# A change to a kernel

A Trainium2 kernel in raw Bass. Each change is traced through the code before it is run; then its result is given, and at the end why.

## The inputs

From the reference program:

~~~python
D_MODEL = 1024
BATCH = 1
SEQ = 512
DEPTH = 1
DEC_BATCH = 1
DEC_SEQ = 1024
PAST_LEN = 128
HEAD_DIM = 64
N_Q_A = 8
N_KV_A = 2
GROUP_A = N_Q_A // N_KV_A
N_HEADS_B = 8
WIDTH_A = N_Q_A * HEAD_DIM
WIDTH_B = N_HEADS_B * HEAD_DIM
MIX_WIDTH = WIDTH_A + WIDTH_B
KV_WIDTH_A = N_KV_A * HEAD_DIM
IN_PROJ_WIDTH = WIDTH_A + 2 * KV_WIDTH_A + 3 * WIDTH_B
Q_BLOCK = 128
GRID_W = 64
ROPE_AXIS_DIM = HEAD_DIM // 2
ROPE_THETA = 10000.0
NA_KH = 8
NA_KW = 16
D_FF = 2816
CONV_W = 3
PLE_DIM = 256
EPS = 1e-6
kernel_name = "hymba_gqa_natten_convffn_ple_encoder"
_drawn_inputs = setup_inputs
def setup_inputs(seed: int = 0) -> dict:
    key = jax.random.key(seed)
    ks = jax.random.split(key, 24)
    f32 = jnp.float32
    def nrm(k, shape, scale):
        return jax.random.normal(k, shape, f32) * scale
    def gain(k, shape):
        return 1.0 + 0.05 * jax.random.normal(k, shape, f32)
    return {
        "x_prompt": nrm(ks[0], (BATCH, SEQ, D_MODEL), 1.0),
        "x_sample": nrm(ks[1], (DEC_BATCH, DEC_SEQ, D_MODEL), 1.0),
        "p_prompt": nrm(ks[2], (DEPTH, BATCH, SEQ, PLE_DIM), 1.0),
        "p_sample": nrm(ks[3], (DEPTH, DEC_BATCH, DEC_SEQ, PLE_DIM), 1.0),
        "attn_norm": gain(ks[4], (DEPTH, D_MODEL)),
        "w_in": nrm(ks[5], (DEPTH, D_MODEL, IN_PROJ_WIDTH), D_MODEL ** -0.5),
        "q_norm_a": gain(ks[6], (DEPTH, HEAD_DIM)),
        "k_norm_a": gain(ks[7], (DEPTH, HEAD_DIM)),
        "rpb_b": nrm(ks[8], (DEPTH, N_HEADS_B, 2 * NA_KH - 1, 2 * NA_KW - 1), 0.1),
        "out_norm_a": gain(ks[9], (DEPTH, WIDTH_A)),
        "out_norm_b": gain(ks[10], (DEPTH, WIDTH_B)),
        "w_out": nrm(ks[11], (DEPTH, MIX_WIDTH, D_MODEL), MIX_WIDTH ** -0.5),
        "ffn_norm": gain(ks[12], (DEPTH, D_MODEL)),
        "w_up": nrm(ks[13], (DEPTH, D_MODEL, 2 * D_FF), D_MODEL ** -0.5),
        "conv_w": nrm(ks[14], (DEPTH, CONV_W, 2 * D_FF), CONV_W ** -0.5),
        "conv_b": nrm(ks[15], (DEPTH, 2 * D_FF), 0.02),
        "w_down": nrm(ks[16], (DEPTH, D_FF, D_MODEL), D_FF ** -0.5),
        "ple_norm": gain(ks[17], (DEPTH, D_MODEL)),
        "w_ple_gate": nrm(ks[18], (DEPTH, D_MODEL, D_MODEL), D_MODEL ** -0.5),
        "w_ple": nrm(ks[19], (DEPTH, PLE_DIM, D_MODEL), PLE_DIM ** -0.5),
        "final_norm": gain(ks[20], (D_MODEL,)),
    }
def setup_inputs(seed=0):
    import zlib
    import numpy as np
    out = dict(_drawn_inputs(seed))
    spreads = {}
    factors = {'conv_b': 4.965, 'ple_norm': 21.724}
    for name, (base, spread) in spreads.items():
        noise = np.random.default_rng([zlib.crc32(name.encode()), seed]).standard_normal(out[name].shape)
        drawn = base * np.exp(spread * noise) if base else spread * noise
        out[name] = __import__('jax').numpy.asarray(drawn.astype(out[name].dtype))
    for name, factor in factors.items():
        out[name] = (out[name] * factor).astype(out[name].dtype)
    return out
~~~

## The kernel

This version passes the check below. Parts that the changes do not touch are left out, as marked.

~~~python
from contextlib import ExitStack
import numpy as np
import concourse.bass as bass
from concourse import mybir
F32 = mybir.dt.float32
F32R = mybir.dt.float32r
ALU = mybir.AluOpType
ACT = mybir.ActivationFunctionType
AXX = mybir.AxisListType.X
P = 128
D = 1024
KT = D // P
TP, TS = 512, 1024
T = TP + TS
GT = 512
G = T // GT
DH = 64
# ... lines 18 to 20 left out
NJ = FF // P
PLE = 256
EPS = 1e-6
GRID = 64
NA_KH, NA_KW = 8, 16
# ... lines 26 to 29 left out
N_IN = 18
# ... lines 31 to 37 left out
NA_TILES = 5
# ... lines 39 to 43 left out
def window(kind, m):
    _, g, t, _ = item(m)
# ... lines 46 to 49 left out
    first = min(max(r - NA_KH // 2, 0), rows - NA_KH)
    base = 0 if g == 0 else TP
    last = min(max(r + 1 - NA_KH // 2, 0), rows - NA_KH)
    if last > first:
        return base + first * GRID, (NA_KH + 1) * GRID, "mid", 0
    return base + first * GRID, NA_KH * GRID, "edge", first - r + NA_KH - 2
# ... lines 56 to 60 left out
for _m in range(ITEMS):
    FILLS["T", _m] = _m + 1 + (_m > V1_AT)
NFILL = len(FILLS)
def build(nc, a):
    ctx = ExitStack()
    with ctx:
        def sem(name):
            return ctx.enter_context(nc.semaphore(name))
        base = ((nc.sbuf_base + 31) // 32) * 32
        KB = 1024
        class Region:
            def __init__(self, at):
                self.at = at
            def __call__(self, name, shape, dt=F32):
                h = nc.alloc_sbuf_tensor_at(name, [P] + list(shape), dt, offset=self.at)
                self.at += ((int(np.prod(shape)) * 4 + 31) // 32) * 32
                return h
        c = Region(base)
        misc = c("misc", [3 + NA_TILES])
        ones_d, ones_half, eps, qk_g = misc[:, 0:1], misc[:, 1:2], misc[:, 2:3], misc[:, 3:3 + NA_TILES]
        gains = c("gains", [4, KT])
        final_g = c("final_g", [KT])
        convw = c("convw", [2 * NJ, 3])
        convb = c("convb", [2 * NJ])
        tok_std = c("tok_std", [24])
        tok_r = c("tok_r", [24])
        rsum = c("rsum", [ITEMS])
        nmax = c("nmax", [ITEMS])
        rinv = c("rinv", [2, 4])
        ident = c("ident", [P])
        squares0 = c.at
        blk = c("blk", [P])
        perm = c("perm", [P])
        colmask = c("colmask", [GRID])
        gate_t = nc.alloc_sbuf_tensor_at("gate_t", [P, GT], F32, offset=squares0)
        assert c.at <= squares0 + 2 * KB, (c.at, squares0)
        B0 = squares0 + 2 * KB
        c = Region(B0)
        NH = c("NH", [KT, T], F32R)
        NL = c("NL", [KT, T], F32R)
        WH = c("WH", [2, D], F32R)
        WL = c("WL", [2, D], F32R)
        raw = c("raw", [2, D])
        H0 = c.at
        H = c("H", [KT, T])
        X0 = c.at
# ... lines 107 to 117 stand in the diff
        qsq = c("qsq", [2, GT])
        qstd = c("qstd", [2, GT])
        qn = c("qn", [2, GT])
        qt = c("qt", [2, GT])
        assert c.at <= END
        c = Region(B0)
        QS = [c(f"QS{s}", [T], F32R) for s in range(2)]
        KH = [c(f"KH{s}", [T], F32R) for s in range(2)]
        KL = [c(f"KL{s}", [T], F32R) for s in range(2)]
        VT = [c(f"VT{s}", [T // P, P], F32R) for s in range(2)]
        PTH = c("PTH", [2, TS // P, 2 * P], F32R)
        PTL = c("PTL", [2, TS // P, 2 * P], F32R)
        qraw = [c(f"qraw{s}", [T]) for s in range(2)]
        kraw = [c(f"kraw{s}", [T]) for s in range(2)]
        PR = c("PR", [2, TS])
        SC = c("SC", [2, 9 * GRID])
        TR = c("TR", [14, GRID])
        assert c.at <= H0, (c.at, H0)
        c = Region(X0)
        vraw = c("vraw", [T])
        acc_o = [c("acc_a", [T]), c("acc_b", [T])]
        sqo = c("sqo", [GT])
        osum = c("osum", [GT])
        TE = [c(f"TE{s}", [14, GRID]) for s in range(2)]
        TM = [c(f"TM{s}", [9, GRID]) for s in range(2)]
        assert c.at <= END, (c.at, END)
        c = Region(X0)
        rstd_h = c("rstd_h", [T])
        c = Region(X0 + 18 * KB)
        to = c("to", [2, 2, GT])
        sqh = c("sqh", [2, GT])
        assert c.at <= END
        c = Region(X0 + 6 * KB)
        u = c("u", [T])
        ca = c("ca", [T])
        cg = c("cg", [T])
        MH = c("MH", [T], F32R)
        ML = c("ML", [T], F32R)
        assert c.at <= END, (c.at, END)
        c = Region(X0 + 6 * KB)
        acc_h = c("acc_h", [T])
        PH = c("PH", [2, T], F32R)
        PL = c("PL", [2, T], F32R)
        sqd = nc.alloc_sbuf_tensor_at("sqd", [P, 2, GT], F32, offset=X0 + 12 * KB)
        ps = ctx.enter_context(nc.psum_tensor("ps", [P, 8, GT], F32))
        def flat(t):
            return t.rearrange("p a b -> p (a b)")
        def at_least(eng, s, v):
            if not isinstance(v, int) or v > 0:
                eng.wait_ge(s, v)
        def cols(g, n=GT):
            return slice(g * n, (g + 1) * n)
        c_ld = sem("c_ld")
        w_ld = [sem("w_ld0"), sem("w_ld1")]
        w_sc = sem("w_sc")
        w_hi = sem("w_hi")
        w_lo = sem("w_lo")
        w_done = sem("w_done")
        stage_end = [sem(f"stage_end{k}") for k in range(4)]
        stored = sem("stored")
        def end_stage(eng, k):
            eng.drain().then_inc(stage_end[k], 1)
            eng.wait_ge(stage_end[k], 5)
        def load_weight(sp, n, slot, wait=True):
            if wait:
                at_least(sp, w_lo, n - 1)
            src = a["w"][bass.ds(n, 1)].rearrange("a p n -> p (a n)")
            nc.sync.dma_start(raw[:, slot, :], src).then_inc(w_ld[slot], 16)
        def scale_weight(pool, n, slot, which, scaled):
            pool.wait_ge(w_ld[slot], landed(n, slot))
            v = raw[:, slot, :].rearrange("p (k n) -> p k n", k=KT)
            g = gains[:, which, :].unsqueeze(2).to_broadcast([P, KT, P])
            nc.gpsimd.tensor_tensor(v, v, g, ALU.mult).then_inc(w_sc, 1)
        def landed(n, slot):
            if isinstance(n, int):
                return 16 * (n // 2 + 1)
            return (n - slot) * 8 + 16
        def split_hi(act, n, slot, scaled):
            if scaled is None:
                act.wait_ge(w_ld[slot], landed(n, slot))
            else:
                act.wait_ge(w_sc, scaled)
            at_least(act, w_done, n - 1)
            nc.scalar.activation(WH[:, slot, :], raw[:, slot, :], ACT.Copy).then_inc(w_hi, 1)
        def split_lo(dve, n, slot):
            dve.wait_ge(w_hi, n + 1)
            nc.vector.tensor_tensor(WL[:, slot, :], raw[:, slot, :], WH[:, slot, :].bitcast(F32),
                                    ALU.subtract).then_inc(w_lo, 1)
        def three_pass(out, wh, wl, xh, xl, first, last):
            nc.tensor.matmul(out, wh, xh, start=first, stop=False)
            nc.tensor.matmul(out, wh, xl, start=False, stop=False)
            return nc.tensor.matmul(out, wl, xh, start=False, stop=last)
        def project(out, slot, g, ks=range(KT)):
            for k in ks:
                mm = three_pass(out, WH[:, slot, cols(k, P)], WL[:, slot, cols(k, P)],
                                NH[:, k, cols(g)], NL[:, k, cols(g)], k == ks[0], k == ks[-1])
            return mm
        st_mm, st_std, st_r, st_bc, st_ok = (sem(f"st_{x}") for x in ("mm", "std", "r", "bc", "ok"))
        def rms_sums(pe, parts, bank):
            j = 0
            for acc, ones, n in parts:
                for i in range(n):
                    mm = nc.tensor.matmul(ps[:, bank, j:j + 1], acc[:, cols(i, P)], ones[:, 0:1], start=True, stop=True)
                    j += 1
            mm.then_inc(st_mm, 1)
        def rms_std(act, call, n, bank):
            act.wait_ge(st_mm, call)
            nc.scalar.activation(tok_std[:, 0:n], ps[:, bank, 0:n], ACT.Sqrt, bias=eps[:, 0:1]).then_inc(st_std, 1)
        def rms_recip(dve, call, n):
            dve.wait_ge(st_std, call)
            nc.vector.reciprocal(tok_r[:, 0:n], tok_std[:, 0:n]).then_inc(st_r, 1)
        def rms_spread(pe, call, b, number, bank, free=None):
            pe.wait_ge(st_r, call)
            if free is not None:
                pe.wait_ge(st_ok, free)
            for j in range(4):
                col = tok_r[:, 4 * b + j:4 * b + j + 1].to_broadcast([P, P])
                mm = nc.tensor.transpose(ps[:, bank, cols(j, P)], col, ident[:, :])
            mm.then_inc(st_bc, 1)
        def rms_row(act, number, bank, dst):
            act.wait_ge(st_bc, number)
            nc.scalar.activation(dst, ps[:, bank, :], ACT.Copy).then_inc(st_ok, 1)
        x_ld = [sem(f"x_ld{k}") for k in range(KT)]
        x_sq, x_acc, x_hi, x_lo = (sem(f"x_{x}") for x in ("sq", "acc", "hi", "lo"))
        p_rdy = sem("p_rdy")
# ... lines 243 to 321 stand in the diff
                    pe.wait_ge(w_lo, n + 1)
                at_least(pe, b_ev if second else a_ev, (i - 1) * 3 + g + 1)
                signal_group(project(ps[:, 3 * second + g, :], second, g), g)
            def mean(i, g):
                pe.wait_ge(q_sq, i * 3 + g + 1)
                at_least(pe, q_std, i * 3 + g)
                nc.tensor.matmul(ps[:, 6, :], blk[:], qsq[:, g % 2, :], start=True, stop=True).then_inc(q_mean, 1)
            def rot(i, g):
# ... lines 330 to 371 stand in the diff
                nc.scalar.activation(qsq[:, g % 2, :], qs[:, g, :], ACT.Square).then_inc(q_sq, 1)
            def std(i, g):
                act.wait_ge(q_mean, i * 3 + g + 1)
# ... lines 375 to 421 stand in the diff
                dve.wait_ge(q_std, k + 1)
                nc.vector.reciprocal(qstd[:, g % 2, :], qstd[:, g % 2, :]).then_inc(q_rec, 1)
                dve.wait_ge(q_rec, k + 1)
                nc.vector.scalar_tensor_tensor(qn[:, g % 2, :], qs[:, g, :], qk_g[:, bass.ds(i, 1)], qstd[:, g % 2, :],
                                               ALU.mult, ALU.mult).then_inc(q_n, 1)
            def rotary(i, g):
                k = i * 3 + g
                tab = cols(max(g - 1, 0))
                dve.wait_ge(q_n, k + 1)
                at_least(dve, q_fin, k)
                nc.vector.tensor_tensor(qt[:, 0, :], qn[:, g % 2, :], rope_c[:, tab], ALU.mult).then_inc(q_part, 1)
                dve.wait_ge(q_rot, k + 1)
# ... lines 434 to 482 stand in the diff
                split_lo(dve, i * 2 + 2, 0)
                for g in range(G):
                    out_plain(i, g, 1)
            split_lo(dve, N_IN - 1, 1)
            for second in range(2):
                for g in range(G):
                    out_plain(BODIES - 1, g, second)
        q_ld, k_ld, v_ld, t_ld, q_hi, k_hi, q_lo, k_lo, tab = (
            [sem(f"{x}{s}") for s in range(2)] for x in ("q_ld", "k_ld", "v_ld", "t_ld", "q_hi", "k_hi", "q_lo", "k_lo", "tab"))
        zeroed, pe_passed, dve_passed = sem("zeroed"), sem("pe_passed"), sem("dve_passed")
        s_rdy, m_done, e_done = sem("s_rdy"), sem("m_done"), sem("e_done")
        t_rdy, t_hi, t_free = ([sem(f"{x}{b}") for b in range(2)] for x in ("t_rdy", "t_hi", "t_free"))
        ri_ok, r_rdy, pv_done, o_copy, o_sum, o_done, o_sq, o_acc = (
            sem(x) for x in ("ri_ok", "r_rdy", "pv_done", "o_copy", "o_sum", "o_done", "o_sq", "o_acc"))
        O_FREE = T_FREE = ACC_FREE_O = TAB_FREE = 1
        TBANK, PVBANK, RBANK = 4, 6, 7
        QROW = {"A": lambda i: (i, 4, 5), "B": lambda i: (i * 3 + 6, i * 3 + 7, i * 3 + 8)}
        def probs(m, w):
            return PR[:, m % 2, 0:w]
        def score_bank(m, w):
            return flat(ps[:, 2 * (m % 2):2 * (m % 2) + 2, :])[:, 0:w]
        def split_blocks(w):
            b = key_blocks(w)
            h = len(b) // 2
            return [b[:h] + b[2 * h:], b[h:2 * h]]
        def places(w):
            b0, b1 = split_blocks(w)
            return sorted((kb, kn, n) for n, (kb, kn) in enumerate(b0 + b1))
# ... lines 511 to 516 left out
        def turned_src(b, n):
            return ps[:, TBANK + b, 0:n * P].rearrange("p (a c) -> p a c", c=P)
        def value_src(b):
            return ps[:, TBANK + b, 0:6 * DH].rearrange("p (a c) -> p a c", c=DH)
# ... lines 521 to 526 left out
        def every_pair(eng, step):
# ... lines 528 to 531 left out
            for kind, p0, n, then in (("A", 0, NPAIR_A, "B"), ("B", NPAIR_A, NPAIR_B, None)):
                with eng.Fori(0, n - 1) as i:
# ... lines 534 to 568 left out
        def s2_pool(pool):
# ... lines 570 to 582 left out
            def body(half, p, last=False):
                pool.wait_ge(o_acc, p * 6 + ACC_FREE_O)
                keys_low(p, 1)
                for b in range(6):
# ... lines 587 to 597 left out
                    nc.gpsimd.tensor_tensor(v, v, sqo[rows, :], ALU.add).then_inc(o_acc, 1)
# ... lines 599 to 603 left out
        def s2_tensor(pe):
            def values(p, s):
                pe.wait_ge(v_ld[s], (p + 1) * 16)
                for b in range(2):
                    pe.wait_ge(t_free[b], fills(p, ("V", s)) - 1 + T_FREE)
                    pe.sem_inc(pe_passed, 1)
                    for j in range(6):
                        mm = nc.tensor.transpose(ps[:, TBANK + b, cols(j, DH)], vraw[cols(s, DH), cols(6 * b + j, P)],
                                                 ident[cols(s, DH), cols(s, DH)])
                    mm.then_inc(t_rdy[b], 1)
            def scores(kind, p, m):
                s, g, t, _ = item(m)
                k0, w, _, _ = window(kind, m)
# ... lines 617 to 620 left out
                for c0 in range(0, w, GT):
# ... lines 622 to 624 left out
                    mm = nc.tensor.matmul(out, q, KL[s][:, k0 + c0:k0 + c0 + n], start=False, stop=True)
                mm.then_inc(s_rdy, 1)
            def turn(kind, p, m):
                _, w, _, _ = window(kind, m)
                pe.wait_ge(e_done, p * ITEMS + m + 1)
                for b, blocks in enumerate(split_blocks(w)):
                    pe.wait_ge(t_free[b], fills(p, ("T", m)) - 1 + T_FREE)
                    for j, (kb, kn) in enumerate(blocks):
                        src = probs(m, w)[:, kb * P:kb * P + kn]
                        mm = nc.tensor.transpose(ps[0:kn, TBANK + b, cols(j, P)], src, ident[:, :])
                    mm.then_inc(t_rdy[b], 1)
            def norm_row(p, b):
                pe.wait_ge(ri_ok, p * 6 + b + 1)
                pe.wait_ge(o_done, p * 6 + b + O_FREE)
                for t in range(4):
                    mm = nc.tensor.transpose(ps[:, RBANK, cols(t, P)], rinv[:, b % 2, t:t + 1].to_broadcast([P, P]),
                                             ident[:, :])
                mm.then_inc(r_rdy, 1)
            def weigh(kind, p, b, m, queries):
                s = b // 3
                k0, w, _, _ = window(kind, m)
                at = (m % 4) * P
                pe.wait_ge(t_free[0], fills(p, ("T", m + queries // P - 1)) + T_FREE)
                pe.wait_ge(t_free[1], fills(p, ("T", m + queries // P - 1)) + T_FREE)
# ... lines 649 to 651 left out
                for kb, kn, n in todo:
                    for x in (PTH, PTL):
                        mm = nc.tensor.matmul(ps[:, PVBANK, at:at + queries], VT[s][0:kn, k0 // P + kb, :],
# ... lines 655 to 657 left out
            def weigh_step(kind, p, m):
                if kind == "A" and m % 2 == 1:
                    mm = weigh(kind, p, (m - 3) // 4, m - 3, 2 * P)
                    if m % 4 == 1:
                        mm.then_inc(pv_done, 1)
                if kind == "B" and m % 2 == 0:
                    weigh(kind, p, (m - 2) // 4, m - 2, P)
                    mm = weigh(kind, p, (m - 2) // 4, m - 1, P)
                    if m % 4 == 0:
                        mm.then_inc(pv_done, 1)
# ... lines 668 to 690 left out
        def s2_scalar(act):
# ... lines 692 to 703 left out
            def exps(kind, p, m):
                _, w, _, _ = window(kind, m)
# ... lines 706 to 709 left out
            def turned(kind, p, m, b):
                _, w, _, _ = window(kind, m)
                act.wait_ge(t_rdy[b], fills(p, ("T", m)))
                nc.scalar.activation(turned_dst(PTH, m, w, b), turned_src(b, len(split_blocks(w)[b])),
                                     ACT.Copy).then_inc(t_hi[b], 1)
            def out_copy(p, b):
# ... lines 716 to 718 left out
                nc.scalar.activation(osum[cols(s, DH), :], ps[DH:P, PVBANK, :], ACT.Copy).then_inc(o_copy, 1)
# ... lines 720 to 757 left out
        def s2_vector(dve):
# ... lines 759 to 763 left out
            def table(i, s, part):
                if part < 2:
# ... lines 766 to 769 left out
                    nc.vector.scalar_tensor_tensor(TE[s][:, rows, :], mirrored, -1.0, colmask[:].unsqueeze(1).to_broadcast([P, 7, GRID]),
                                                   ALU.mult, ALU.add).then_inc(tab[s], 1)
# ... lines 772 to 780 left out
            def row_max(kind, p, m):
                s, g, t, _ = item(m)
                _, w, which, r0 = window(kind, m)
# ... lines 784 to 796 left out
            def turned_low(kind, p, m, b):
                _, w, _, _ = window(kind, m)
                dve.wait_ge(t_hi[b], fills(p, ("T", m)))
# ... lines 800 to 804 left out
            def out(p, b):
# ... lines 806 to 808 left out
                nc.vector.tensor_tensor(osum[rows, :], ps[0:DH, PVBANK, :], osum[rows, :], ALU.add).then_inc(o_sum, 1)
# ... lines 810 to 812 left out
                nc.vector.tensor_tensor(dst, osum[rows, :], ps[rows, RBANK, :], ALU.mult).then_inc(o_done, 1)
# ... lines 814 to 856 left out
        oh_hi, oh_lo, r_free, r_t, r_s, h_up, h_sq, h_acc, acc_zero = (
            sem(x) for x in ("oh_hi", "oh_lo", "r_free", "r_t", "r_s", "h_up", "h_sq", "h_acc", "acc_zero"))
        o_rdy = sem("o_rdy")
# ... lines 860 to 868 left out
        def s3_pool(pool):
# ... lines 870 to 874 left out
            def body(i, last=False):
                for second in range(2):
                    if not last:
                        scale_weight(pool, i * 2 + (OUT0 + 2 + second), second, 1, None)
                    for g in range(G):
                        c = i * 6 + (3 * second + g)
                        pool.wait_ge(h_sq, c + 1)
                        pool.wait_ge(h_acc, c + 1)
                        nc.gpsimd.tensor_tensor(rstd_h[:, cols(g)], rstd_h[:, cols(g)], sqh[:, (3 * second + g) % 2, :],
                                                ALU.add).then_inc(h_acc, 1)
# ... lines 885 to 889 left out
        def s3_tensor(pe):
# ... lines 891 to 893 left out
            def body(i, first=False):
                for second in range(2):
                    n = i * 2 + (OUT0 + second)
                    pe.wait_ge(w_lo, n + 1)
                    for g in range(G):
                        c = i * 6 + (3 * second + g)
                        if first and second == 0:
                            pe.wait_ge(oh_lo, KT * (g + 1))
                        at_least(pe, r_free, (c - G) * 2 + 2)
                        project(ps[:, 2 * g, :], second, g, range(KT // 2))
                        mm = project(ps[:, 2 * g + 1, :], second, g, range(KT // 2, KT))
                        mm.then_inc(o_rdy if g < 2 else w_done, 1)
# ... lines 906 to 908 left out
        def s3_scalar(act):
            rms_std(act, G + 1, 24, 6)
            split_hi(act, OUT0, 0, OUT0 + 1)
            def split(g):
                for k in range(KT):
                    nc.scalar.activation(NH[:, k, cols(g)], H[:, k, cols(g)], ACT.Copy).then_inc(oh_hi, 1)
# ... lines 915 to 920 left out
            def body(i):
                for second in range(2):
                    n = i * 2 + (OUT0 + second)
                    split_hi(act, n + 1, 1 - second, n + 2)
                    for g in range(G):
                        c = i * 6 + (3 * second + g)
                        act.wait_ge(h_up, c + 1)
                        at_least(act, h_acc, c)
                        src = H[:, bass.ds(i * 2 + second, 1), cols(g)].rearrange("p a n -> p (a n)")
                        nc.scalar.activation(sqh[:, (3 * second + g) % 2, :], src, ACT.Square).then_inc(h_sq, 1)
# ... lines 931 to 933 left out
        def s3_vector(dve):
# ... lines 935 to 941 left out
            dve.wait_ge(st_ok, G + 6)
            def body(i, first=False):
                for second in range(2):
                    n = i * 2 + (OUT0 + second)
                    split_lo(dve, n + 1, 1 - second)
                    for g in range(G):
# ... lines 948 to 950 left out
                        else:
                            dve.wait_ge(w_done, n + 1)
# ... lines 953 to 995 left out
            def body(j, odd):
                n = first_tile(j)
                scale_weight(pool, n, odd, 2, None)
                scale_weight(pool, n + 1, 1 - odd, 2, None)
# ... lines 1000 to 1008 left out
        def s4_tensor(pe):
# ... lines 1010 to 1012 left out
            def up(n, slot, bank, freed, first=False):
                pe.wait_ge(w_lo, n + 1)
                at_least(pe, u_done, freed)
                for g in range(G):
                    if first:
                        pe.wait_ge(n_lo, KT * (g + 1))
                    mm = project(ps[:, bank + g, :], slot, g)
                mm.then_inc(w_done, 1)
            def down(n, slot, j, last=False):
                pe.wait_ge(w_lo, n + 1)
                pe.wait_ge(m_lo, j + 1)
                for c in range(NTILE):
# ... lines 1025 to 1031 left out
                    mm = three_pass(ps[:, bank, :], WH[:, slot, cols(m, P)], WL[:, slot, cols(m, P)], MH[:, cols(g)],
# ... lines 1033 to 1037 left out
            def body(j, odd):
                n = first_tile(j)
                pe.wait_ge(h_add, (j - 2) * NTILE + (20 + H_FREE))
                up(n, odd, 0, j * 2 - 1)
                up(n + 1, 1 - odd, 3, j * 2)
                down(n + 2, odd, j - 1)
# ... lines 1044 to 1075 left out
            def body(j, odd, last=False):
                n = first_tile(j)
                scaled = FF0 + 1 + j * 2
                split_hi(act, n + 1, 1 - odd, scaled + 1)
                gate_out(j - 1)
                split_hi(act, n + 2, odd, None)
                centre(j, 0)
                split_hi(act, n + 3, 1 - odd, None if last else scaled + 2)
# ... lines 1084 to 1148 left out
            def body(j, odd):
                n = first_tile(j)
                split_lo(dve, n + 1, 1 - odd)
                if isinstance(j, int) and j == 1:
                    gate_out(0, FF0 + 1)
                else:
                    gate_out(j - 1, n - 2 if not isinstance(j, int) or j > 1 else FF0 + 1)
                split_lo(dve, n + 2, odd)
                taps(j, 0, n)
                add_down(j - 1, n + 2, split_next=(n + 3, 1 - odd))
# ... lines 1159 to 1190 left out
            def body(q, odd):
                n = q * 3 + PLE0
                scale_weight(pool, n + 1, 1 - odd, 3, None)
                scale_weight(pool, n + 2, odd, 3, None)
            in_halves(pool, body)
        def s5_tensor(pe):
# ... lines 1197 to 1201 left out
            def body(q, odd):
                n = q * 3 + PLE0
                pe.wait_ge(w_lo, n + 1)
                for c in range(6):
                    mm_, g = divmod(c, G)
                    pe.wait_ge(g_up, q * 6 + (c + 1))
                    for k in range(2):
                        w = cols(2 * mm_ + k, P)
                        mm = three_pass(ps[:, c, :], WH[:, odd, w], WL[:, odd, w], PH[:, k, cols(g)], PL[:, k, cols(g)],
                                        k == 0, k == 1)
                    mm.then_inc(pl_rdy if c < 5 else w_done, 1)
                for second in range(2):
                    slot = (odd + 1 + second) % 2
                    pe.wait_ge(w_lo, n + 2 + second)
                    for g in range(G):
                        c = 3 * second + g
                        pe.wait_ge(g_acc, q * 6 + (c - 2 + 1 + ACC_FREE))
                        mm = project(ps[:, 6 + c % 2, :], slot, g)
# ... lines 1220 to 1225 left out
        def s5_scalar(act):
# ... lines 1227 to 1234 left out
            def body(q, odd):
                n = q * 3 + PLE0
                split_hi(act, n + 1, 1 - odd, q * 2 + (SCALED4 + 1))
                for second in range(2):
                    slot = (odd + second) % 2
                    split_hi(act, n + 2 + second, slot, q * 2 + (SCALED4 + 2) if second == 0 else None)
                    for g in range(G):
                        c = 3 * second + g
                        act.wait_ge(g_t, q * 6 + (c + 1))
                        nc.scalar.activation(gate_t[:], gate_t[:], ACT.Sigmoid).then_inc(g_sig, 1)
                        act.wait_ge(g_up, q * 6 + (c + 1 + UP_FREE))
                        src = H[:, bass.ds(q * 2 + second, 1), cols(g)].rearrange("p a n -> p (a n)")
                        nc.scalar.activation(ps[:, 6 + c % 2, :], src, ACT.Square).then_inc(g_sq, 1)
# ... lines 1248 to 1291 left out
        def _(sp):
# ... lines 1293 to 1302 left out
        def _(pool):
# ... lines 1304 to 1313 left out
        def _(pe):
# ... lines 1315 to 1324 left out
        def _(act):
# ... lines 1326 to 1335 left out
        def _(dve):
# ... lines 1337 to 1345 left out
def shape_constants():
# ... lines 1347 to 1351 left out
    perm = np.zeros((P, P), f)
    first = k[k % 32 < 16]
# ... lines 1354 to 1366 left out
def layout(x):
# ... lines 1368 to 1377 left out
    head = [pair[:P], pair[P:2 * P], pair[2 * P:3 * P], pair[3 * P:], 512 + k]
# ... lines 1379 to 1395 left out
    gains = np.concatenate([feature_rows(x["attn_norm"][0]), feature_rows(o_gain), feature_rows(x["ffn_norm"][0]),
# ... lines 1397 to 1411 left out
    a["qkv"] = nc.dram_tensor("qkv", (N_IN, P, T), F32, kind="Internal").ap()
# ... lines 1413 to 1423 left out
~~~

## The check

Each version is built for the chip and then run in the instruction-level simulator with its race detector on. The run must end, and the outputs must be finite and agree with the reference within bounds. A version can fail by a data race, a semaphore race, a deadlock, NaN or inf, wrong values, a read of memory that it has not written, or a refusal by the build. The simulator fills memory that was never written with NaN and refuses most reads of bytes that still belong to an earlier tile.

## Change 1, to the kernel above

~~~diff
--- before.py
+++ after.py
@@ -107,11 +107,12 @@
         END = nc.sbuf_usable_end
         c = Region(H0)
         xst = c("xst", [KT, GT])
-        sqx = c("sqx", [2, GT])
-        accx = c("accx", [GT])
+        sqx = c("sqx", [4, GT])
+        accx = c("accx", [2, GT])
         rstd = c("rstd", [T])
         oa = c("oa", [T])
         ob = c("ob", [T])
+        oq = c("oq", [T])
         rope_c = c("rope_c", [TS])
         rope_s = c("rope_s", [TS])
         qs = c("qs", [G, GT])
@@ -243,79 +244,93 @@
         a_ev, b_ev = sem("a_ev"), sem("b_ev")
         q_sq, q_mean, q_std, q_rec, q_n, q_rot, q_part, q_fin = (
             sem(f"q_{x}") for x in ("sq", "mean", "std", "rec", "n", "rot", "part", "fin"))
-        st_a, st_b = sem("st_a"), sem("st_b")
+        st_a, st_b, st_h = sem("st_a"), sem("st_b"), sem("st_h")
+        t_ldc = sem("t_ldc")
         BODIES = N_IN // 2
+        FIRST = [("gains", gains), ("eps", eps), ("ones_d", ones_d), ("ident", ident)]
+        LATER = [("blk", blk), ("perm", perm), ("qk_g", qk_g), ("rope_c", rope_c), ("rope_s", rope_s), ("colmask", colmask),
+                 ("ones_half", ones_half), ("final_g", final_g), ("convw", convw), ("convb", convb)]
         def group_ready(eng, n, g):
-            if g < 2:
+            if g == 2:
+                eng.wait_ge(w_done, n + 1)
+            elif isinstance(n, int) and n < 2:
+                eng.wait_ge(p_rdy, 2 * g + n + 1)
+            else:
                 eng.wait_ge(p_rdy, 2 * n + g + 1)
-            else:
-                eng.wait_ge(w_done, n + 1)
         def signal_group(mm, g):
             mm.then_inc(p_rdy if g < 2 else w_done, 1)
+        def plain_view(t):
+            return t[:] if len(t.shape) == 2 else flat(t[:])
         def s1_sync(sp):
-            consts = [(ident, "ident"), (blk, "blk"), (perm, "perm"), (colmask, "colmask"), (ones_d, "ones_d"),
-                      (ones_half, "ones_half"), (eps, "eps"), (gains, "gains"), (final_g, "final_g"), (qk_g, "qk_g"),
-                      (convw, "convw"), (convb, "convb"), (rope_c, "rope_c"), (rope_s, "rope_s")]
             def load_x(g, k):
                 at_least(sp, x_lo, KT * (g - 1) + k + 1)
+                at_least(sp, x_sq, KT * (g - 1) + k + 1)
                 nc.sync.dma_start(xst[:, k, :], a["xT"][cols(k, P), cols(g)]).then_inc(x_ld[k], 16)
-            for k in range(KT):
-                load_x(0, k)
-            load_weight(sp, 0, 0, wait=False)
-            for t, name in consts:
-                v = t[:] if len(t.shape) == 2 else flat(t[:])
-                nc.sync.dma_start(v, a[name]).then_inc(c_ld, 16)
-            load_weight(sp, 1, 1, wait=False)
-            for g in (1, 2):
+            for g in (0, 1):
                 for k in range(KT):
                     load_x(g, k)
+            for name, t in LATER:
+                nc.sync.dma_start(plain_view(t), a[name]).then_inc(t_ldc, 16)
+            for k in range(KT):
+                load_x(2, k)
+            load_weight(sp, 2, 0)
+            load_weight(sp, 3, 1)
+            sp.wait_ge(b_ev, 3)
+            nc.sync.dma_start(a["qkv"][NA_TILES], ob[:]).then_inc(st_b, 16)
             def body(i, head):
                 load_weight(sp, i * 2 + 2, 0)
                 load_weight(sp, i * 2 + 3, 1)
-                first = i if head else i * 2
-                second = i + NA_TILES if head else i * 2 + 1
-                sp.wait_ge(q_fin if head else a_ev, (i + 1) * 3)
-                nc.sync.dma_start(a["qkv"][bass.ds(first, 1)].rearrange("a p n -> p (a n)"), oa[:]).then_inc(st_a, 16)
+                if head:
+                    sp.wait_ge(q_fin, i * 3)
+                    nc.sync.dma_start(a["qkv"][bass.ds(i - 1, 1)].rearrange("a p n -> p (a n)"), oq[:]).then_inc(st_h, 16)
+                if not head or isinstance(i, int) and i == NA_TILES:
+                    sp.wait_ge(a_ev, (i + 1) * 3)
+                    nc.sync.dma_start(a["qkv"][bass.ds(i * 2, 1)].rearrange("a p n -> p (a n)"), oa[:]).then_inc(st_a, 16)
+                second = i * 2 + 1 if not head or isinstance(i, int) and i == NA_TILES else i + NA_TILES
                 sp.wait_ge(b_ev, (i + 1) * 3)
                 nc.sync.dma_start(a["qkv"][bass.ds(second, 1)].rearrange("a p n -> p (a n)"), ob[:]).then_inc(st_b, 16)
-            with sp.Fori(0, NA_TILES) as i:
+            with sp.Fori(1, NA_TILES) as i:
                 body(i, True)
-            with sp.Fori(NA_TILES, BODIES - 1) as i:
+            body(NA_TILES, True)
+            with sp.Fori(NA_TILES + 1, BODIES - 1) as i:
                 body(i, False)
             i = BODIES - 1
             sp.wait_ge(a_ev, 3 * (i + 1))
             nc.sync.dma_start(a["qkv"][2 * i], oa[:]).then_inc(st_a, 16)
             sp.wait_ge(b_ev, 3 * (i + 1))
             nc.sync.dma_start(a["qkv"][2 * i + 1], ob[:]).then_inc(st_b, 16)
-            sp.wait_ge(st_a, 16 * BODIES)
+            sp.wait_ge(st_a, 16 * (BODIES - NA_TILES))
             sp.wait_ge(st_b, 16 * BODIES)
-        NCONST = 14
+            sp.wait_ge(st_h, 16 * NA_TILES)
+            sp.wait_ge(t_ldc, 16 * len(LATER))
         def s1_pool(pool):
-            pool.wait_ge(c_ld, 16 * NCONST)
+            pool.wait_ge(c_ld, 16 * len(FIRST))
             scale_weight(pool, 0, 0, 0, 1)
+            scale_weight(pool, 1, 1, 0, 2)
             for g in range(G):
                 for k in range(1, KT):
                     pool.wait_ge(x_sq, KT * g + k + 1)
                     if k == 1:
-                        if g:
-                            pool.wait_ge(st_mm, g)
-                        ins = nc.gpsimd.tensor_tensor(accx[:], sqx[:, 0, :], sqx[:, 1, :], ALU.add)
+                        if g > 1:
+                            pool.wait_ge(st_mm, g - 1)
+                        ins = nc.gpsimd.tensor_tensor(accx[:, g % 2, :], sqx[:, 0, :], sqx[:, 1, :], ALU.add)
                     else:
                         pool.wait_ge(x_acc, (KT - 1) * g + k - 1)
-                        ins = nc.gpsimd.tensor_tensor(accx[:], accx[:], sqx[:, k % 2, :], ALU.add)
+                        ins = nc.gpsimd.tensor_tensor(accx[:, g % 2, :], accx[:, g % 2, :], sqx[:, k % 4, :], ALU.add)
                     ins.then_inc(x_acc, 1)
-                if g == 0:
-                    scale_weight(pool, 1, 1, 0, 2)
             with pool.Fori(0, BODIES - 1) as i:
                 scale_weight(pool, i * 2 + 2, 0, 0, i * 2 + 3)
                 scale_weight(pool, i * 2 + 3, 1, 0, i * 2 + 4)
         def s1_tensor(pe):
-            pe.wait_ge(c_ld, 16 * NCONST)
+            SUMBANK, ROWBANK = 6, 7
             def sums(g):
                 pe.wait_ge(x_acc, (KT - 1) * (g + 1))
-                rms_sums(pe, [(accx, ones_d, 4)], 4)
+                rms_sums(pe, [(accx[:, g % 2, :], ones_d, 4)], SUMBANK)
             def spread(g):
-                rms_spread(pe, g + 1, 0, g + 1, 5, g if g else None)
+                rms_spread(pe, g + 1, 0, g + 1, ROWBANK, g if g else None)
+            def slice_of(n, g, k):
+                return three_pass(ps[:, 3 * n + g, :], WH[:, n, cols(k, P)], WL[:, n, cols(k, P)],
+                                  NH[:, k, cols(g)], NL[:, k, cols(g)], k == 0, k == KT - 1)
             def main(i, g, second):
                 n = i * 2 + second
                 if g == 0:
@@ -330,42 +345,76 @@
                 pe.wait_ge(q_n, i * 3 + g + 1)
                 at_least(pe, q_part, (i * 3 + g) * 2)
                 nc.tensor.matmul(ps[:, 7, :], perm[:], qn[:, g % 2, :], start=True, stop=True).then_inc(q_rot, 1)
-            def body(i, first=False):
-                for g in range(G):
-                    if first:
-                        sums(g)
-                        pe.wait_ge(x_lo, KT * (g + 1))
-                    main(i, g, 0)
-                    if first:
-                        spread(g)
-                    if g == 1:
-                        mean(i, 0)
-                mean(i, 1)
-                rot(i, 0)
-                if first:
-                    pe.wait_ge(st_ok, G)
+            def first_body():
+                pe.wait_ge(c_ld, 16 * len(FIRST))
+                pe.wait_ge(w_lo, 1)
+                for g in range(2):
+                    for k in range(KT):
+                        pe.wait_ge(x_lo, KT * g + k + 1)
+                        mm0 = slice_of(0, g, k)
+                        if g == 0 and k == 0:
+                            pe.wait_ge(w_lo, 2)
+                        mm1 = slice_of(1, g, k)
+                        if k == KT - 1:
+                            mm0.then_inc(p_rdy, 1)
+                            mm1.then_inc(p_rdy, 1)
+                        if g == 1 and k == 4:
+                            sums(0)
+                spread(0)
+                for k in range(KT):
+                    pe.wait_ge(x_lo, KT * 2 + k + 1)
+                    mm = slice_of(0, 2, k)
+                mm.then_inc(w_done, 1)
+                sums(1)
+                for k in range(KT):
+                    mm = slice_of(1, 2, k)
+                    if k == 3:
+                        spread(1)
+                mm.then_inc(w_done, 1)
+                sums(2)
+                spread(2)
+                pe.wait_ge(st_ok, G)
+                pe.wait_ge(t_ldc, 16 * len(LATER))
+            def body(i):
+                main(i, 0, 0)
+                mean(i - 1, 0)
+                main(i, 1, 0)
+                mean(i - 1, 1)
+                main(i, 2, 0)
+                rot(i - 1, 0)
+                mean(i - 1, 2)
                 main(i, 0, 1)
-                mean(i, 2)
-                rot(i, 1)
+                rot(i - 1, 1)
                 main(i, 1, 1)
-                rot(i, 2)
+                rot(i - 1, 2)
                 main(i, 2, 1)
-            body(0, True)
-            with pe.Fori(1, NA_TILES) as i:
+            first_body()
+            body(1)
+            with pe.Fori(2, NA_TILES) as i:
                 body(i)
-            with pe.Fori(NA_TILES, BODIES) as i:
+            body(NA_TILES)
+            with pe.Fori(NA_TILES + 1, BODIES) as i:
                 for second in range(2):
                     for g in range(G):
                         main(i, g, second)
         def s1_scalar(act):
-            act.wait_ge(c_ld, 16 * NCONST)
-            split_hi(act, 0, 0, 1)
+            for slot, (name, t) in enumerate(FIRST[:2]):
+                nc.scalar.dma_start(raw[:, slot, :], a["w"][slot]).then_inc(w_ld[slot], 16)
+                nc.scalar.dma_start(plain_view(t), a[name]).then_inc(c_ld, 16)
+            for name, t in FIRST[2:]:
+                nc.scalar.dma_start(plain_view(t), a[name]).then_inc(c_ld, 16)
+            act.wait_ge(c_ld, 16 * len(FIRST))
             def x_split(g):
                 for k in range(KT):
                     act.wait_ge(x_ld[k], 16 * (g + 1))
-                    at_least(act, x_acc, (KT - 1) * g + k - 2 if k > 2 else (KT - 1) * g + (k == 2))
-                    nc.scalar.activation(sqx[:, k % 2, :], xst[:, k, :], ACT.Square).then_inc(x_sq, 1)
                     nc.scalar.activation(NH[:, k, cols(g)], xst[:, k, :], ACT.Copy).then_inc(x_hi, 1)
+                    if g == 0 and k == 0:
+                        split_hi(act, 0, 0, 1)
+                    if g == 0 and k == 2:
+                        split_hi(act, 1, 1, 2)
+                    free = (KT - 1) * g + (k - 4 if k > 4 else (k == 4) - (k < 3 and 3 - k))
+                    at_least(act, x_acc, free)
+                    nc.scalar.activation(sqx[:, k % 4, :], xst[:, k, :], ACT.Square).then_inc(x_sq, 1)
             def square(i, g):
                 act.wait_ge(a_ev, i * 3 + g + 1)
                 at_least(act, q_mean, i * 3 + (0, -1, 1)[g])
@@ -375,47 +424,48 @@
                 at_least(act, q_n, i * 3 + (0, -1, 1)[g])
                 nc.scalar.activation(qstd[:, g % 2, :], ps[:, 6, :], ACT.Sqrt, bias=eps[:, 0:1]).then_inc(q_std, 1)
             def row(g):
-                rms_row(act, g + 1, 5, rstd[:, cols(g)])
+                rms_row(act, g + 1, 7, rstd[:, cols(g)])
+            def body(i):
+                split_hi(act, i * 2 + 1, 1, i * 2 + 2)
+                square(i - 1, 0)
+                square(i - 1, 1)
+                std(i - 1, 0)
+                std(i - 1, 1)
+                square(i - 1, 2)
+                std(i - 1, 2)
+                split_hi(act, i * 2 + 2, 0, i * 2 + 3)
             x_split(0)
-            split_hi(act, 1, 1, 2)
-            rms_std(act, 1, 4, 4)
             x_split(1)
+            rms_std(act, 1, 4, 6)
+            x_split(2)
             row(0)
-            rms_std(act, 2, 4, 4)
-            x_split(2)
-            square(0, 0)
+            rms_std(act, 2, 4, 6)
+            split_hi(act, 2, 0, 3)
             row(1)
-            square(0, 1)
-            std(0, 0)
-            rms_std(act, 3, 4, 4)
+            rms_std(act, 3, 4, 6)
             row(2)
-            square(0, 2)
-            std(0, 1)
-            split_hi(act, 2, 0, 3)
-            std(0, 2)
-            with act.Fori(1, NA_TILES) as i:
-                split_hi(act, i * 2 + 1, 1, i * 2 + 2)
-                square(i, 0)
-                square(i, 1)
-                std(i, 0)
-                square(i, 2)
-                std(i, 1)
-                split_hi(act, i * 2 + 2, 0, i * 2 + 3)
-                std(i, 2)
-            with act.Fori(NA_TILES, BODIES - 1) as i:
+            act.wait_ge(t_ldc, 16 * len(LATER))
+            body(1)
+            with act.Fori(2, NA_TILES) as i:
+                body(i)
+            body(NA_TILES)
+            with act.Fori(NA_TILES + 1, BODIES - 1) as i:
                 split_hi(act, i * 2 + 1, 1, i * 2 + 2)
                 split_hi(act, i * 2 + 2, 0, i * 2 + 3)
             split_hi(act, N_IN - 1, 1, N_IN)
         def s1_vector(dve):
-            dve.wait_ge(c_ld, 16 * NCONST)
-            split_lo(dve, 0, 0)
             def x_low(g):
                 for k in range(KT):
                     dve.wait_ge(x_hi, KT * g + k + 1)
                     nc.vector.tensor_tensor(NL[:, k, cols(g)], xst[:, k, :], NH[:, k, cols(g)].bitcast(F32),
                                             ALU.subtract).then_inc(x_lo, 1)
+                    if g == 0 and k == 0:
+                        split_lo(dve, 0, 0)
+                    if g == 0 and k == 2:
+                        split_lo(dve, 1, 1)
             def out_a(i, g):
                 group_ready(dve, i * 2, g)
+                at_least(dve, q_n, (i - 1) * 3 + g + 1)
                 nc.vector.tensor_tensor(qs[:, g, :], ps[:, g, :], rstd[:, cols(g)], ALU.mult).then_inc(a_ev, 1)
             def head_norm(i, g):
                 k = i * 3 + g
@@ -434,49 +484,56 @@
                 nc.vector.tensor_tensor(qt[:, 1, :], ps[:, 7, :], rope_s[:, tab], ALU.mult).then_inc(q_part, 1)
                 dve.wait_ge(q_part, k * 2 + 2)
                 if g == 0:
-                    dve.wait_ge(st_a, i * 16)
-                nc.vector.tensor_tensor(oa[:, cols(g)], qt[:, 0, :], qt[:, 1, :], ALU.add).then_inc(q_fin, 1)
+                    at_least(dve, st_h, i * 16)
+                nc.vector.tensor_tensor(oq[:, cols(g)], qt[:, 0, :], qt[:, 1, :], ALU.add).then_inc(q_fin, 1)
             def out_plain(i, g, second):
                 group_ready(dve, i * 2 + second, g)
                 if g == 0:
-                    dve.wait_ge(st_b if second else st_a, i * 16)
+                    if second:
+                        at_least(dve, st_b, i * 16)
+                    else:
+                        at_least(dve, st_a, (i - NA_TILES) * 16)
                 dst = ob if second else oa
                 nc.vector.tensor_tensor(dst[:, cols(g)], ps[:, 3 * second + g, :], rstd[:, cols(g)],
                                         ALU.mult).then_inc(b_ev if second else a_ev, 1)
-            def tail(i):
-                head_norm(i, 1)
-                rotary(i, 0)
+            def body(i, last=False):
+                first = out_plain if last else (lambda i, g, _: out_a(i, g))
+                split_lo(dve, i * 2 + 1, 1)
+                head_norm(i - 1, 0)
+                first(i, 0, 0)
+                head_norm(i - 1, 1)
+                first(i, 1, 0)
+                rotary(i - 1, 0)
+                head_norm(i - 1, 2)
+                first(i, 2, 0)
+                split_lo(dve, i * 2 + 2, 0)
+                rotary(i - 1, 1)
                 out_plain(i, 0, 1)
-                head_norm(i, 2)
-                rotary(i, 1)
+                rotary(i - 1, 2)
                 out_plain(i, 1, 1)
-                rotary(i, 2)
                 out_plain(i, 2, 1)
             x_low(0)
-            split_lo(dve, 1, 1)
+            x_low(1)
             rms_recip(dve, 1, 4)
-            x_low(1)
+            x_low(2)
+            rms_recip(dve, 2, 4)
             dve.wait_ge(st_ok, 1)
             out_a(0, 0)
-            rms_recip(dve, 2, 4)
-            x_low(2)
+            out_plain(0, 0, 1)
+            split_lo(dve, 2, 0)
+            rms_recip(dve, 3, 4)
             dve.wait_ge(st_ok, 2)
             out_a(0, 1)
-            rms_recip(dve, 3, 4)
-            head_norm(0, 0)
+            out_plain(0, 1, 1)
             dve.wait_ge(st_ok, 3)
+            dve.wait_ge(t_ldc, 16 * len(LATER))
             out_a(0, 2)
-            split_lo(dve, 2, 0)
-            tail(0)
-            with dve.Fori(1, NA_TILES) as i:
-                split_lo(dve, i * 2 + 1, 1)
-                out_a(i, 0)
-                out_a(i, 1)
-                head_norm(i, 0)
-                out_a(i, 2)
-                split_lo(dve, i * 2 + 2, 0)
-                tail(i)
-            with dve.Fori(NA_TILES, BODIES - 1) as i:
+            out_plain(0, 2, 1)
+            body(1)
+            with dve.Fori(2, NA_TILES) as i:
+                body(i)
+            body(NA_TILES, True)
+            with dve.Fori(NA_TILES + 1, BODIES - 1) as i:
                 split_lo(dve, i * 2 + 1, 1)
                 for g in range(G):
                     out_plain(i, g, 0)
~~~

### Trace

1. Hunks in order.
 - Hunk 1: `sqx` goes from [2] to [4] slots, `accx` from one to two, and `oq` is new.
 - Hunk 2: adds `st_h` and `t_ldc`; splits constants into FIRST (4) and LATER (10); changes `group_ready`, the sync loads and stores, the Pool sums, the tensor `sums`/`spread` banks (4/5 to 6/7) and `slice_of`.
 - Hunk 3: tensor order (`first_body`, `body` with means and rotations one tile behind); the scalar engine issues the weight 0/1 and FIRST DMAs; new `x_split`.
 - Hunk 4: scalar and vector schedules; `out_a` waits on `q_n`.
 - Hunk 5: rotary output goes to `oq`; `st_a` counts are offset by NA_TILES; new vector `body`.

2. Space. From H0, in KiB: xst 16, sqx 8, accx 4, rstd/oa/ob/oq 24, ropes 8, qs 6, qsq/qstd/qn/qt 16, total 82. H is 48, so X0 = H0+48. The unchanged region at X0+6 with u, ca, cg, MH, ML ends at H0+48+6+30 = H0+84, under the same END. 82 < 84, so it fits.

3. First loads. Scalar issues `raw[:, slot, :]` with `w_ld[slot]` +16, and FIRST with `c_ld` +16 each. Waits are for 64, the full sum of four, so no partial count is used. Can SP's later `w_ld[0]` increment mix with scalar's? `load_weight(sp, 2, 0)` waits `w_lo` 1, and that followed `w_hi` 1, `w_sc` 1 and `w_ld[0]` 16. Load 3 waits `w_lo` 2. Ordered. `landed(2,0)` = 32 matches two loads.

4. Constants. Pool waits `c_ld` before gains; tensor before ones_d and ident; scalar before eps. Vector no longer waits `c_ld`, but first touches qk_g and ropes in `body(1)`, after its `t_ldc` 160 wait. blk and perm are read after tensor's `t_ldc` wait. SP itself waits `t_ldc` before leaving the stage, covering convw and the others. The misc columns for eps and qk_g share a row but are different bytes.

5. xst reuse. Square now comes after the NH copy, so is `x_lo` enough to free xst? No, and `at_least(sp, x_sq, KT * (g - 1) + k + 1)` covers that reader; `x_lo` covers the copy (through `x_hi`) and the subtract.

6. sqx slots. `free` at g=1: k=0 gives 4, k=1 gives 5, k=2 gives 6, k=3 gives 7, k=4 gives 8, k=5 gives 8, k=7 gives 10. Slot 0 at k=0 was last read by g=0's add k=4, count 4. Slot 3 at k=3 was last read by add 7, count 7. Slot 0 at k=4 needs g=1's add k=1, count 8. Slot 1 at k=5 was also read by that add, count 8. Slot 3 at k=7 needs add 3, count 10. All exact.

7. accx. g=1 writes slot 1, which is fresh. g=2 writes slot 0 after `st_mm` 1, the end of `sums(0)`. Pool's own chain waits `x_acc` from k=2 on.

8. Opening on tensor. n=0 uses banks 0..2 and n=1 banks 3..5; sums use 6 and rows 7. Could an interleaved `start` clear another group's bits? The Trainium skill's PSUM page says a start clears only its own 2 KiB bank in the written quadrants; every open group here has its own bank, so no. `w_lo` 2 comes from vector after x_low k=2 and needs scalar's copy 2 and `w_sc` 2, neither of which needs tensor. No cycle.

9. Counts. p_rdy: g=0 gives 1 (n=0) and 2 (n=1), g=1 gives 3 and 4. `2 * g + n + 1` yields 1,2,3,4. Tile n=2, g=0 waits 5, the next. g=2: w_done 1, then 2.

10. Norm chain. Can `sums(1)` overwrite bank 6 under `rms_std` 1? Tensor has passed `spread(0)`, which waits `st_r` 1 and hence `st_std` 1. Can `rms_recip` 2 overwrite tok_r while `spread(0)` reads it? Vector has not yet waited `st_ok` 1, but `st_std` 2 comes after scalar's `row(0)`, which waited `st_bc` 1. Recip 3 is likewise behind `row(1)`. tok_std: `rms_std` 2 needs `st_mm` 2, issued after `st_r` 1. Bank 7: `spread(1)` waits `st_ok` 1.

11. Possible cycle in the opening. Scalar after x_split(2): row(0), std 2, split_hi(2) needing `w_sc` 3 and `w_done` 1. `w_sc` 3 needs SP's load 2 (`w_lo` 1) and Pool's g=2 adds, whose k=1 needs `st_mm` 1. `sums(0)` sits in g=1, k=4, needing x_acc 7 and x_lo 13. Vector reaches x_lo 16 before waiting `st_std` 1, and scalar reaches x_hi 16 before `st_mm` 1. Vector's split_lo(2) needs only `w_hi` 3; recip 3 follows and releases `spread(2)`. Scalar row(1) needs `spread(1)`, which needs `st_r` 2, issued before vector's first outputs. It progresses.

12. `body(1)`. Tensor main(1,0,0): w_lo 3, a_ev 1. mean(0,0): q_sq 1; scalar reaches it after split_hi(3), w_sc 4 and w_done 2, all available. Vector: split_lo(3), head_norm(0,0) on q_std 1, out_a(1,0) on p_rdy 5 and q_n 1. mean(0,1) follows main(1,1,0) on a_ev 2. rotary(0,0) needs rot(0,0) after main(1,2,0) on a_ev 3, already there. mean(0,2) needs q_sq 3 and q_std 2; scalar issues std(0,1) before square(0,2), which waits q_mean 1. split_lo(4) needs w_hi 5, w_done 3 and SP load 4, which follows the ob store on b_ev 3. rot(0,1) follows main(1,0,1) on w_lo 4, b_ev 1. No cycle.

13. Is qs overwritten while still read? out_a(i,g) waits `q_n` (i-1)*3+g+1; q_n follows q_std, q_mean and q_sq of that group, so Square and head_norm are both done. qn slot 0 for head_norm(i-1,2) follows rotary(i-1,0), which waited q_rot and q_part. qsq: square index 3 waits q_mean 3, index 4 waits 2, both exact. qstd slot 0 at index 2 waits q_n 1.

14. Middle trip i=3. rotary(2,0) waits st_h 32: stores of tiles 0 and 1, made in SP bodies 1 and 2. SP body 3 waits q_fin 9 and stores tile 2. ob goes to row 8; vector waited st_b 48, three stores.

15. i=5. Vector uses out_plain to oa with `(i - NA_TILES) * 16` = 0, skipped. SP stores oq to row 4, oa to row 10 on a_ev 18, ob to row 11. At i=6 st_a 16 holds. The last body waits st_a 48: stores 5, 6, 7. Final waits 64, 144 and 80 match 4, 9 and 5 stores. Weights 2..17 load once each, and scalar and vector split every one: 11 and 12 at i=5, 13..16 in the loop, 17 last.

16. Totals left to later stages: st_mm 3, st_ok 3, p_rdy 4+32 = 36, w_done 18, as before. Omitted stage lines might name `NCONST`, `c_ld` or `st_a`; that is not visible.

17. Weighing. No fault found. The riskiest new access is the early `rms_recip(dve, 2, 4)` into tok_r, closed by `rms_std(act, 2, 4, 6)` standing after `row(0)`; next is out_a's write of qs, closed by `at_least(dve, q_n, (i - 1) * 3 + g + 1)`. The forecast is that the version passes.

Verdict before the run: it passes the check (chance of passing: 88 in 100).

### Result

The version passed the check. It also gave the right result on a Trainium2 chip.

## Why change 1 passed

A near version failed with a data race:

~~~text
RaceCondition: Single-core race (core 0)
WRITE(qs_79) without proper synchronization with prior op READ(qs_79) which is DVE instruction #39, but this WRITE is only synchronized with DVE instructions through #38.
Prior Instruction I-9124 : DVE TensorScalarPtr wait:S[q_rec]>=1 out=[dt.float32@qn_82_set:[[1024, 128], [1, 512]]] in=[dt.float32@qs_79_set:[[1536, 128], [1, 512]], dt.float32@misc_49_set+3:[[8, 128], [1, 1]], dt.float32@qstd_81_set:[[1024, 128], [1, 512]]] op0=AluOpType.mult reverse0=False op1=AluOpType.mult reverse1=False apply_transpose=False is_tensor_scalar_addr=False is_scalar_tensor_tensor=True is_tensor_tensor_scan=False negate_second_output=False  update:S[q_n]++1
[cut]
~~~

From that version to this one:

~~~diff
--- before.py
+++ after.py
@@ -466,4 +466,5 @@
             def out_a(i, g):
                 group_ready(dve, i * 2, g)
+                at_least(dve, q_n, (i - 1) * 3 + g + 1)
                 nc.vector.tensor_tensor(qs[:, g, :], ps[:, g, :], rstd[:, cols(g)], ALU.mult).then_inc(a_ev, 1)
             def head_norm(i, g):
~~~

The change moves the head norm of tile i-1 into vector body i, directly in front of the write that refills the same buffer. `head_norm(i - 1, 0)` ends with a `scalar_tensor_tensor` that reads `qs[:, 0, :]`, and `first(i, 0, 0)` then writes that group through `out_a`. The old schedule finished each tile in `tail`. There every `rotary` ran `dve.wait_ge(q_n, k + 1)` before the next tile's `out_a`.

The near version lacked only `at_least(dve, q_n, (i - 1) * 3 + g + 1)`. Its message names DVE #39, which waits `q_rec` at 1, reads `qs_79` and `misc`, and writes `qn_82`. That is `head_norm(0, 0)`. The unsynchronised write is likely `out_a(1, 0)`, since the message does not print it. Its `group_ready` wait, `p_rdy` 5, says nothing about #39, and the last DVE sync reached #38, likely the reciprocal.

With the line, `out_a(1, 0)` waits `q_n` 1, `out_a(1, 1)` waits 2 and `out_a(1, 2)` waits 3, each incremented by the read in question. For i = 0 the value is at most 0 and `at_least` emits nothing, as no earlier reader exists.

The rule, that queue order alone does not order a write after a read on VectorE, comes from the message. The Trainium skill's VectorE page covers only read-after-write there. The near version on a chip: not run.

The trace in hindsight. The forecast was right. Step 13 decided it: it asked whether `qs` is overwritten while read and closed it with the `q_n` wait, the one line by which the near version differs. Step 17 ranked the early `rms_recip(dve, 2, 4)` above it; that access is closed too, by `rms_std(act, 2, 4, 6)` standing after `row(0)`. The recounts hold: 82 against 84 KiB, `p_rdy` 36, and final store waits of 64, 144 and 80. Step 16 left open whether omitted stage lines use `NCONST`, `c_ld` or `st_a`; the pass settles that nothing there breaks the build or the simulated run.

To carry over. When a software-pipelining change moves a buffer's last reader directly in front of its next writer on the same engine, check that a wait on that engine, or an explicit drain, covers that reader's completion before the write, and find which wait in the old order had supplied this unseen.
